# A change to a kernel

A Trainium2 kernel in Tile. Each change is traced through the code before it is run; then its result is given, and at the end why.

## The inputs

From the reference program:

~~~python
D_MODEL = 1024
BATCH = 1
SEQ = 512
DEPTH = 2
N_MIXERS = 2
N_A = (DEPTH + 1) // 2
N_B = DEPTH // 2
M_HEADS = 8
M_QK_DIM = 64
M_V_DIM = D_MODEL // M_HEADS
M_CHUNK = 64
M_F_BIAS_LO = 3.0
M_F_BIAS_HI = 6.0
M_IN_WIDTH = 2 * M_HEADS * M_QK_DIM + 2 * D_MODEL + 4 * M_HEADS
DILATED_GROUPS = ((128, 1), (512, 4), (2048, 16))
N_GROUPS = len(DILATED_GROUPS)
A_HEADS = 8
A_HEAD_DIM = D_MODEL // A_HEADS
A_IN_WIDTH = N_GROUPS * 3 * A_HEADS * A_HEAD_DIM
ROPE_DIM = A_HEAD_DIM // 4
ROPE_THETA = 500000.0
NEG_INF = -1e30
FFN_HIDDEN = -(-(8 * D_MODEL) // (3 * 256)) * 256
PLE_DIM = 256
EPS = 1e-6
kernel_name = "hybrid_mlstm_dilated_attn_encoder"
_first_inputs = setup_inputs
_narrow_inputs = setup_inputs
~~~

The reference program's inputs, by name, type and shape:

~~~text
x: float32 [1, 512, 1024]
p: float32 [2, 1, 512, 256]
positions: int32 [1, 512]
norm_mix: float32 [2, 1024]
a_w_in: float32 [1, 1024, 3104]
a_gate_bias: float32 [1, 32]
a_head_norm: float32 [1, 8, 128]
a_w_out: float32 [1, 1024, 1024]
b_w_in: float32 [1, 1024, 9216]
b_w_out: float32 [1, 1024, 1024]
norm_ffn: float32 [2, 1024]
w_gate: float32 [2, 1024, 2816]
w_up: float32 [2, 1024, 2816]
w_down: float32 [2, 2816, 1024]
norm_ple: float32 [2, 1024]
ple_gate: float32 [2, 1024, 1024]
ple_proj: float32 [2, 256, 1024]
final_norm: float32 [1024]
~~~

## The kernel

This version passes the check below.

~~~python
import math
from contextlib import ExitStack
import numpy as np
import concourse.bass as bass
import concourse.tile as tile
from concourse import mybir
from concourse._compat import with_exitstack
from concourse.masks import make_identity
F32 = mybir.dt.float32
F32R = mybir.dt.float32r
I32 = mybir.dt.int32
AF = mybir.ActivationFunctionType
ALU = mybir.AluOpType
AX = mybir.AxisListType
PSUM = bass.MemoryType.PSUM
DRAM = bass.MemoryType.DRAM
S, D, P = 512, 1024, 128
KT = D // P
NH = 8
FF = 2816
JT = FF // P
EPS = 1e-6
NEG = -1e30
WST = 3
@with_exitstack
def encoder_kernel(
    ctx: ExitStack,
    tc: tile.TileContext,
    x: bass.AP,
    p: bass.AP,
    positions: bass.AP,
    norm_mix: bass.AP,
    a_w_in: bass.AP,
    a_gate_bias: bass.AP,
    a_head_norm: bass.AP,
    a_w_out: bass.AP,
    b_w_in: bass.AP,
    b_w_out: bass.AP,
    norm_ffn: bass.AP,
    w_gate: bass.AP,
    w_up: bass.AP,
    w_down: bass.AP,
    norm_ple: bass.AP,
    ple_gate: bass.AP,
    ple_proj: bass.AP,
    final_norm: bass.AP,
    out: bass.AP,
    stop: str = "",
    dbg=None,
):
    nc = tc.nc
    V, A, G, T = nc.vector, nc.scalar, nc.gpsimd, nc.tensor
    cst = ctx.enter_context(tc.tile_pool(name="cst", bufs=1))
    up = ctx.enter_context(tc.tile_pool(name="up", bufs=1))
    wp = ctx.enter_context(tc.tile_pool(name="wp", bufs=1))
    sm = ctx.enter_context(tc.tile_pool(name="sm", bufs=1))
    pp = ctx.enter_context(tc.tile_pool(name="pp", bufs=1, space=PSUM))
    dr = ctx.enter_context(tc.tile_pool(name="dr", bufs=1, space=DRAM))
    cnt = [0]
    def nm(s):
        cnt[0] += 1
        return f"{s}_{cnt[0]}"
    def ut(shape=(P, S), dt=F32, tag="u", bufs=62):
        return up.tile(list(shape), dt, tag=tag, name=nm(tag), bufs=bufs)
    def small(shape, tag, bufs=2, dt=F32):
        return sm.tile(list(shape), dt, tag=tag, name=nm(tag), bufs=bufs)
    def ps(tag="pj", shape=(P, S), bufs=3):
        return pp.tile(list(shape), F32, tag=tag, name=nm(tag), bufs=bufs)
    def f(t):
        return t.bitcast(F32)
    def a_tile(t, i):
        return t[:, i * P:(i + 1) * P]
    def b_tile(t, r):
        return t[:, r::4]
    def tok_b(t):
        return t.rearrange("p (u r) -> p r u", r=4)
    def b_ord(t):
        return t.rearrange("p (r u) -> p r u", r=4)
    def wload(src, r0, nk, c0, ncol=256):
        stg = wp.tile([P, KT, 256], F32, tag="wst", name=nm("wst"), bufs=WST)
        nc.sync.dma_start(
            stg[:, :nk, :ncol],
            src[r0:r0 + nk * P, c0:c0 + ncol].rearrange("(k p) c -> p k c", p=P))
        return stg
    def wsplit(src, shape, eng=V):
        hi = wp.tile(list(shape), F32R, tag="wh", name=nm("wh"), bufs=3)
        lo = wp.tile(list(shape), F32R, tag="wl", name=nm("wl"), bufs=3)
        A.copy(hi, src)
        eng.tensor_tensor(lo, src, f(hi), op=ALU.subtract)
        return hi, lo
    def wcols(stg, nk, c, eng=V):
        return wsplit(stg[:, :nk, c * P:(c + 1) * P], (P, nk, P), eng)
    def mm3(o, ah, al, bh, bl, start, stop_):
        T.matmul(o, ah, bh, start=start, stop=False)
        T.matmul(o, ah, bl, start=False, stop=False)
        T.matmul(o, al, bh, start=False, stop=stop_)
    ident = cst.tile([P, P], F32, name="ident")
    make_identity(nc, ident)
    ones = cst.tile([P, 1], F32, name="ones")
    V.memset(ones, 1.0)
    warm = small((P, 1), "warm", 1)
    A.copy(warm, ones)
    hT = [cst.tile([P, S], F32, name=f"hT{k}") for k in range(KT)]
    NW_MIX, NW_FFN, NW_PLE, NW_HEAD = 0, 16, 32, 48
    nrow, nrow2 = ut((16, P)), ut((40, P))
    nw = cst.tile([P, 56], F32, name="nw")
    def norm_cols(rows, c0):
        t = ps("s", (P, rows.shape[0]), 3)
        T.transpose(t, rows, ident[:rows.shape[0], :rows.shape[0]])
        V.tensor_copy(nw[:, c0:c0 + rows.shape[0]], t)
    xt = [[None] * 2 for _ in range(4)]
    for hf in range(2):
        for i in range(4):
            if 4 * hf + i == 2:
                nc.sync.dma_start(nrow, norm_mix.rearrange("l (k p) -> (l k) p", p=P))
            t = ut()
            nc.sync.dma_start(t, x[0, i * P:(i + 1) * P, hf * 512:(hf + 1) * 512])
            xt[i][hf] = t
    for idx, src in enumerate((norm_ffn, norm_ple)):
        nc.sync.dma_start(nrow2[16 * idx:16 * idx + 16, :], src.rearrange("l (k p) -> (l k) p", p=P))
    nc.sync.dma_start(nrow2[32:40, :], a_head_norm.rearrange("l k p -> (l k) p"))
    norm_cols(nrow, 0)
    class Norm:
        def __init__(self, wcol):
            self.wcol = wcol
            self.xh, self.xl = [], []
            self.q = None
            self.rcol = None
        def add(self, k, square=True):
            h = hT[k]
            w = nw[:, self.wcol + k:self.wcol + k + 1]
            hi, lo = ut(dt=F32R), ut(dt=F32R)
            A.activation(hi, h, AF.Copy, scale=w)
            V.scalar_tensor_tensor(lo, h, w, f(hi), op0=ALU.mult, op1=ALU.subtract)
            self.xh.append(hi)
            self.xl.append(lo)
            if square:
                self.square(k)
        def square(self, k):
            s = ut()
            A.activation(s, hT[k], AF.Square)
            if self.q is None:
                self.q = s
            else:
                (G if k < KT - 1 else V).tensor_tensor(self.q, self.q, s, op=ALU.add)
        def stats(self, btiles=False):
            sp = ps("s", (P, 8), 3)
            for i in range(4):
                T.matmul(sp[:, i:i + 1], a_tile(self.q, i), ones, start=True, stop=True)
                if btiles:
                    T.matmul(sp[:, 4 + i:5 + i], b_tile(self.q, i), ones, start=True, stop=True)
            self.rcol = rsqrt_cols(sp[:, :8 if btiles else 4], 8 if btiles else 4, 1.0 / D)
        def bcast(self, by_pe=False):
            if by_pe:
                bp = ps("s", (P, S), 3)
                for i in range(4):
                    T.matmul(bp[:, i * P:(i + 1) * P], self.rcol[:, i:i + 1].to_broadcast([P, P]), ident,
                             start=True, stop=True)
                self.rB = ut()
                V.tensor_copy(self.rB, bp)
                return
            d = dr.tile([S], F32, tag="rbd", name=nm("rbd"), bufs=2)
            nc.sync.dma_start(d.rearrange("(i p) -> p i", p=P), self.rcol[:, 0:4])
            self.rB = ut()
            nc.sync.dma_start(self.rB, d.partition_broadcast(P))
        def ra(self, i):
            return self.rcol[:, i:i + 1]
        def rb(self, r):
            return self.rcol[:, 4 + r:5 + r]
    nhalf = cst.tile([P, 8], F32, name="nhalf")
    G.memset(nhalf, -0.5)
    def rsqrt_cols(src, n, scale):
        ms = small((P, n), f"ms{n}")
        V.tensor_scalar(ms, src, scale, EPS, op0=ALU.mult, op1=ALU.add)
        r = small((P, n), f"rs{n}")
        t = small((P, n), f"rt{n}")
        G.tensor_tensor(r, ms, nhalf[:, :n], op=ALU.pow)
        G.tensor_tensor(t, r, r, op=ALU.mult)
        G.tensor_tensor(t, t, ms, op=ALU.mult)
        G.tensor_scalar(t, t, -0.5, 1.5, op0=ALU.mult, op1=ALU.add)
        G.tensor_tensor(r, r, t, op=ALU.mult)
        return r
    ssx = small((P, 2, 4), "ssx", 1)
    for hf in range(2):
        for i in range(4):
            t = ut()
            A.activation(t, xt[i][hf], AF.Square, accum_out=ssx[:, hf, i:i + 1])
    def done(tiles):
        for k, t in enumerate(tiles):
            nc.sync.dma_start(dbg[k * P:(k + 1) * P, :], t)
    NROW = 40
    keep = ut((NROW, S))
    G.memset(keep, 1.0)
    G.memset(keep[0:8].rearrange("p (i t) -> p i t", i=4)[:, :, 0:1], 0.0)
    G.memset(keep[32:40].rearrange("p (i t) -> p i t", i=4)[:, :, 127:128], 0.0)
    m = ut((NROW, S))
    c = ut((NROW, S))
    G.memset(m, 0.0)
    G.memset(c, 0.0)
    gs = cst.tile([NROW, 3, 4], F32, name="gs")
    G.memset(gs, 0.0)
    bm = ut()
    G.memset(bm, 0.0)
    n = Norm(NW_MIX)
    for k in range(KT):
        tp = ps("s", (P, S), 3)
        for r in range(4):
            T.transpose(tp[:, r * P:(r + 1) * P],
                        xt[r][k // 4][:, (k % 4) * P:(k % 4 + 1) * P], ident)
        V.tensor_copy(hT[k], tp)
        n.add(k, False)
        if k == 3:
            V.tensor_tensor(ssx[:, 0], ssx[:, 0], ssx[:, 1], op=ALU.add)
            n.rcol = rsqrt_cols(ssx[:, 0], 4, 1.0 / D)
    a_in = a_w_in[0]
    gsm = small((P, KT, 4, 8), "gsm", 1)
    nc.scalar.dma_start(gsm.rearrange("p k b c -> p k (b c)"),
                        a_in[:, 3072:3104].rearrange("(k p) c -> p k c", p=P))
    gst = wp.tile([P, KT, 256], F32, tag="wst", name="gst", bufs=WST)
    G.memset(gst[:, :, :P], 0.0)
    G.tensor_copy(gst[:, :, :P].rearrange("p k (b c) -> p k b c", b=4)[:, :, :, 0:8], gsm)
    gbias = cst.tile([NROW, 2], F32, name="gbias")
    G.memset(gbias, 0.0)
    for e in range(4):
        g0 = 32 * (e % 2)
        nc.scalar.dma_start(gbias[g0:g0 + 8, e // 2:e // 2 + 1],
                            a_gate_bias[:, 8 * e:8 * e + 8].rearrange("a e -> e a"))
    gh, gl = wcols(gst, KT, 0)
    gp = ps()
    for k in range(KT):
        mm3(gp, gh[:, k], gl[:, k], n.xh[k], n.xl[k], k == 0, k == KT - 1)
    n.bcast(by_pe=True)
    ig = ut((NROW, S))
    zf = ut((NROW, S))
    V.tensor_tensor(ig, gp[0:NROW], n.rB[0:NROW], op=ALU.mult)
    V.tensor_tensor(zf, gp[64:64 + NROW], n.rB[64:64 + NROW], op=ALU.mult)
    V.tensor_scalar(ig, ig, gbias[:, 0:1], None, op0=ALU.add)
    lf = ut((NROW, S))
    A.activation(lf, zf, AF.Abs, bias=gbias[:, 1:2])
    A.activation(lf, lf, AF.Exp, scale=-1.0)
    A.activation(lf, lf, AF.Ln, bias=1.0)
    V.tensor_scalar(zf, zf, gbias[:, 1:2], 0.0, op0=ALU.add, op1=ALU.min)
    V.tensor_tensor(lf, zf, lf, op=ALU.subtract)
    V.tensor_tensor_scan(c[0:8], keep[0:8], lf[0:8], 0.0, ALU.mult, ALU.add)
    V.tensor_tensor_scan(c[32:40, ::-1], keep[32:40, ::-1], lf[32:40, ::-1], 0.0, ALU.mult, ALU.add)
    V.tensor_tensor_scan(m[0:8], lf[0:8], ig[0:8], 0.0, ALU.add, ALU.max)
    V.tensor_tensor_scan(m[32:40, ::-1], lf[32:40, ::-1], ig[32:40, ::-1], 0.0, ALU.add, ALU.max)
    arow = ut((NROW, S))
    V.tensor_tensor(arow, c, m, op=ALU.subtract)
    ad = dr.tile([16, S], F32, name="ad")
    nc.sync.dma_start(ad[0:8], arow[0:8])
    nc.sync.dma_start(ad[8:16], arow[32:40])
    V.tensor_tensor(bm[0:NROW], ig, c, op=ALU.subtract)
    A.activation(bm[64:64 + NROW], m, AF.Exp, scale=-1.0)
    c4 = c.rearrange("p (i t) -> p i t", i=4)
    V.tensor_copy(gs[0:8, 0, :], c4[0:8, :, 127])
    V.tensor_copy(gs[32:40, 0, :], c4[32:40, :, 0])
    V.tensor_tensor(gs[0:8, 1, 0:3], gs[0:8, 0, 0:3], gs[0:8, 0, 1:4], op=ALU.add)
    V.tensor_tensor(gs[0:8, 2, 0:2], gs[0:8, 1, 0:2], gs[0:8, 0, 2:4], op=ALU.add)
    V.tensor_tensor(gs[32:40, 1, 1:4], gs[32:40, 0, 1:4], gs[32:40, 0, 0:3], op=ALU.add)
    V.tensor_tensor(gs[32:40, 2, 2:4], gs[32:40, 1, 2:4], gs[32:40, 0, 0:2], op=ALU.add)
    gx = ut((NROW, 12, NROW))
    V.tensor_tensor(gx, ident[:NROW, :NROW].unsqueeze(1).to_broadcast([NROW, 12, NROW]),
                    gs.rearrange("p d i -> p (d i)").unsqueeze(2).to_broadcast([NROW, 12, NROW]), op=ALU.mult)
    bcol = cst.tile([P, 5, 4, NROW], F32, name="bcol")
    amask = cst.tile([P, 2, P], F32, name="amask")
    G.memset(amask, 0.0)
    for d, sg in ((0, 1), (1, -1)):
        G.affine_select(out=amask[:, d, :], in_=amask[:, d, :], pattern=[[sg, P]], compare_op=ALU.is_ge,
                        fill=NEG, base=0, channel_multiplier=-sg)
    def rowload(src, c0, eng=V):
        stg = wload(src, 0, KT, c0)
        return [wsplit(stg[:, 4 * e:4 * e + 4, :], (P, 4, 256), eng) for e in range(2)]
    def rowproj(src, c0, xsl, evict, halves=None):
        halves = halves or rowload(src, c0)
        for i in range(4):
            o = ps("pj", (P, 256), 3)
            for k in range(KT):
                wh, wl = halves[k // 4]
                mm3(o, xsl(n.xh[k], i), xsl(n.xl[k], i), wh[:, k % 4], wl[:, k % 4], k == 0, k == KT - 1)
            evict(o, i)
    def pair_proj(pr):
        stg = wp.tile([P, KT, 256], F32, tag="wst", name=nm("wst"), bufs=WST)
        for e in range(2):
            nc.sync.dma_start(stg[:, :, e * P:(e + 1) * P],
                              a_in[:, 512 * e + P * pr:512 * e + P * pr + P].rearrange("(k p) c -> p k c", p=P))
        qk = []
        for e in range(2):
            wh, wl = wcols(stg, KT, e, V if pr else G)
            o = ps()
            for k in range(KT):
                mm3(o, wh[:, k], wl[:, k], n.xh[k], n.xl[k], k == 0, k == KT - 1)
            t = ut()
            V.tensor_tensor(t, o, n.rB, op=ALU.mult)
            for hh in range(2):
                own, oth = (slice(64 * g, 64 * g + 64) for g in (hh, 1 - hh))
                if e == 0:
                    hi, lo = ut(dt=F32R), ut(dt=F32R)
                    A.activation(hi[own], t[own], AF.Copy, scale=0.125)
                    A.activation(hi[oth], t[own], AF.Copy, scale=0.125)
                    V.scalar_tensor_tensor(lo[own], t[own], 0.125, f(hi[own]), op0=ALU.mult, op1=ALU.subtract)
                    V.scalar_tensor_tensor(lo[oth], t[own], 0.125, f(hi[own]), op0=ALU.mult, op1=ALU.subtract)
                    qk.append((hi, lo))
                else:
                    st = ut(dt=F32R)
                    A.copy(st[own], t[own])
                    V.tensor_tensor(st[oth], t[own], f(st[own]), op=ALU.subtract)
                    qk.append(st)
        vt = [ut((P, 2, P + 1)) for _ in range(4)]
        for i in range(4):
            G.memset(vt[i][:, :, P:P + 1], 1.0)
        rowproj(a_in, D + 256 * pr, a_tile, lambda o, i: A.activation(
            vt[i][:, :, 0:P], o.rearrange("p (h d) -> p h d", h=2), AF.Copy, scale=n.ra(i)),
            rowload(a_in, D + 256 * pr, V if pr else G))
        return qk, vt
    def gate_proj(pr):
        og = [ut((P, 2, 256)) for _ in range(2)]
        def o_evict(o, i):
            t = og[i // 2][:, i % 2]
            A.activation(t, o, AF.Sigmoid, scale=n.ra(i))
        rowproj(a_in, 2 * D + 256 * pr, a_tile, o_evict)
        return og
    late = {}
    def bcast_rows(h):
        rows = []
        for d in range(2):
            ab = ut()
            nc.sync.dma_start(ab, ad[8 * d + h].partition_broadcast(P))
            rows.append(ab.rearrange("p (i q) -> p i q", i=4))
        return rows
    mh, ml = [], []
    def mlstm_pair(pr, qk, vt):
        hs = [ut() for _ in range(2)]
        ssq = small((P, 2, 4), "ssq", 4)
        def weigh(hh):
            h = 2 * pr + hh
            rows = bcast_rows(h)
            (qh, ql), k = qk[hh], qk[2 + hh]
            pt = [[None] * 4, [None] * 4]
            for s in range(4):
                sp = ps("s", (P, S), 3)
                T.matmul(sp, k[:, s * P:(s + 1) * P], qh, start=True, stop=False)
                T.matmul(sp, k[:, s * P:(s + 1) * P], ql, start=False, stop=True)
                for d in range(2):
                    w = ut()
                    w4 = w.rearrange("p (i q) -> p i q", i=4)
                    e = 32 * d + h
                    late["pool"] = G.tensor_tensor(w4[:, s], rows[d][:, s], amask[:, d, :], op=ALU.add)
                    n_ = 3 - s if d == 0 else s
                    if n_:
                        js = slice(s + 1, 4) if d == 0 else slice(0, s)
                        g = bcol[:, 1:1 + n_, s, e] if d == 0 else bcol[:, n_:0:-1, s, e]
                        G.tensor_tensor(w4[:, js], rows[d][:, js], g.unsqueeze(2).to_broadcast([P, n_, P]), op=ALU.add)
                    lo, hi = (s * P, S) if d == 0 else (0, (s + 1) * P)
                    A.activation(w[:, lo:hi], w[:, lo:hi], AF.Exp, bias=bcol[:, 0, s, e:e + 1])
                    V.tensor_tensor(w[:, lo:hi], w[:, lo:hi], sp[:, lo:hi], op=ALU.mult)
                    pt[d][s] = w
            return pt
        def values_of(hh, pt):
            h = 2 * pr + hh
            for j in range(4):
                o = ps("o", (P, 2, P + 1), 2)
                for d in range(2):
                    ks = list(range(0, j + 1)) if d == 0 else list(range(j, 4))
                    for s in ks:
                        T.matmul(o[:, d, :], pt[d][s][:, j * P:(j + 1) * P], vt[s][:, hh, :],
                                 start=s == ks[0], stop=s == ks[-1])
                den = small((P, 2), "den", 4)
                V.scalar_tensor_tensor(den, o[:, :, P], -1.0, bcol[:, 4, j, h::32], op0=ALU.mult, op1=ALU.max)
                V.tensor_tensor(den, o[:, :, P], den, op=ALU.max)
                V.reciprocal(den, den)
                dst = hs[hh][:, j * P:(j + 1) * P]
                A.activation(dst, o[:, 0, 0:P], AF.Copy, scale=den[:, 0:1])
                V.scalar_tensor_tensor(dst, o[:, 1, 0:P], den[:, 1:2], dst, op0=ALU.mult, op1=ALU.add)
                sq = small((P, P), "sq", 2)
                A.activation(sq, dst, AF.Square, accum_out=ssq[:, hh, j:j + 1])
        pts = [weigh(0), weigh(1)]
        for hh in range(2):
            values_of(hh, pts[hh])
        return hs, ssq
    def finish_pair(pr, hs, ssq, og):
        rn = rsqrt_cols(ssq.rearrange("p h i -> p (h i)"), 8, 1.0 / P)
        for hh in range(2):
            h = 2 * pr + hh
            tp = ps("s", (P, S), 3)
            for j in range(4):
                dst = hs[hh][:, j * P:(j + 1) * P]
                V.scalar_tensor_tensor(dst, dst, rn[:, 4 * hh + j:4 * hh + j + 1],
                                       og[j // 2][:, j % 2, hh * P:hh * P + P], op0=ALU.mult, op1=ALU.mult)
                T.transpose(a_tile(tp, j), dst, ident)
            w = nw[:, NW_HEAD + h:NW_HEAD + h + 1]
            hi, lo = ut(dt=F32R), ut(dt=F32R)
            A.activation(hi, tp, AF.Copy, scale=w)
            V.scalar_tensor_tensor(lo, tp, w, f(hi), op0=ALU.mult, op1=ALU.subtract)
            mh.append(hi)
            ml.append(lo)
    first = pair_proj(0)
    norm_cols(nrow2, 16)
    bp = ps("s", (P, 4, P), 3)
    for i in range(4):
        T.transpose(bp[:, i, :], bm[:, i * P:(i + 1) * P], ident)
    A.copy(bcol[:, 0], bp[:, :, 0:NROW])
    A.copy(bcol[:, 4], bp[:, :, 64:64 + NROW])
    gb = ps("s", (P, 3, 4 * NROW), 3)
    T.matmul(gb.rearrange("p d e -> p (d e)"), ones[:NROW].to_broadcast([NROW, P]),
             gx.rearrange("p a b -> p (a b)"), start=True, stop=True)
    V.tensor_copy(bcol[:, 1:4].rearrange("p d i e -> p (d i e)"), gb.rearrange("p d e -> p (d e)"))
    cells = [mlstm_pair(pr, *(pair_proj(pr) if pr else first)) for pr in range(4)]
    ogs = [gate_proj(0)]
    for pr in range(4):
        if pr < 3:
            ogs.append(gate_proj(pr + 1))
        finish_pair(pr, *cells[pr], ogs[pr])
    def colproj(src, xh, xl, nk, evict, ncols):
        for c2 in range(ncols // 256):
            o = [ps(), ps()]
            for k0 in range(0, nk, KT):
                kn = min(KT, nk - k0)
                st = wload(src, k0 * P, kn, 256 * c2)
                for cc in range(2):
                    wh, wl = wcols(st, kn, cc)
                    for k in range(kn):
                        mm3(o[cc], wh[:, k], wl[:, k], xh[k0 + k], xl[k0 + k],
                            k0 + k == 0, k0 + k == nk - 1)
                    if k0 + kn == nk:
                        evict(o[cc], 2 * c2 + cc)
    def residual(nxt):
        def ev(o, k):
            V.tensor_tensor(hT[k], o, hT[k], op=ALU.add)
            nxt.add(k)
        return ev
    nf = Norm(NW_FFN)
    colproj(a_w_out[0], mh, ml, KT, residual(nf), D)
    if stop == "mix0":
        return done(hT)
    nf.stats()
    nf.bcast()
    def ffn(l, n, nxt, rows=True):
        ah, al = [], []
        for j2 in range(JT // 2):
            sg = wload(w_gate[l], 0, KT, 256 * j2)
            su = wload(w_up[l], 0, KT, 256 * j2)
            for cc in range(2):
                og_ = ps()
                wh, wl = wcols(sg, KT, cc)
                for k in range(KT):
                    mm3(og_, wh[:, k], wl[:, k], n.xh[k], n.xl[k], k == 0, k == KT - 1)
                gt = ut()
                V.tensor_tensor(gt, og_, n.rB, op=ALU.mult)
                A.activation(gt, gt, AF.Silu)
                ou = ps("o", (P, S), 2)
                wh, wl = wcols(su, KT, cc)
                for k in range(KT):
                    mm3(ou, wh[:, k], wl[:, k], n.xh[k], n.xl[k], k == 0, k == KT - 1)
                u = ut()
                V.tensor_tensor(u, ou, n.rB, op=ALU.mult)
                V.tensor_tensor(u, u, gt, op=ALU.mult)
                hi, lo = ut(dt=F32R), ut(dt=F32R)
                A.copy(hi, u)
                V.tensor_tensor(lo, u, f(hi), op=ALU.subtract)
                ah.append(hi)
                al.append(lo)
        pt = ple_in(l)
        colproj(w_down[l], ah, al, JT, residual(nxt), D)
        if rows:
            nxt.stats()
            nxt.bcast()
        return pt
    def ple_in(l):
        rows = []
        for r in range(4):
            t = ut((P, 256))
            nc.sync.dma_start(t, p[l, 0, r * P:(r + 1) * P, :])
            rows.append(t)
        ph, pl = [], []
        for k in range(2):
            tp = ps("s", (P, S), 3)
            for r in range(4):
                T.transpose(tp[:, r * P:(r + 1) * P], rows[r][:, k * P:(k + 1) * P], ident)
            hi, lo = ut(dt=F32R), ut(dt=F32R)
            A.copy(hi, tp)
            V.tensor_tensor(lo, tp, f(hi), op=ALU.subtract)
            ph.append(hi)
            pl.append(lo)
        return ph, pl
    def ple(l, n, nxt, pt):
        ph, pl = pt
        pend = {}
        def ev(o, k):
            t = ut()
            V.tensor_tensor(t, o, n.rB, op=ALU.mult)
            A.activation(t, t, AF.Sigmoid)
            c2, cc = k // 2, k % 2
            if cc == 0:
                pend["w"] = wload(ple_proj[l], 0, 2, 256 * c2)
            wh, wl = wcols(pend["w"], 2, cc)
            o2 = ps("s", (P, S), 3)
            for kk in range(2):
                mm3(o2, wh[:, kk], wl[:, kk], ph[kk], pl[kk], kk == 0, kk == 1)
            V.tensor_tensor(t, t, o2, op=ALU.mult)
            V.tensor_tensor(hT[k], t, hT[k], op=ALU.add)
            nxt.add(k)
        colproj(ple_gate[l], n.xh, n.xl, KT, ev, D)
        nxt.stats(btiles=True)
        nxt.bcast()
    with tc.issue_after(late["pool"].ins):
        ROPE = 32
        inv = (500000.0 ** (-np.arange(0, ROPE, 2, dtype=np.float64) / ROPE)).astype(np.float32)
        frow = small((1, 32), "frow", 1)
        for e in range(16):
            G.memset(frow[:, e::16], float(inv[e]))
        fps = ps("s", (32, 1), 3)
        T.matmul(fps, frow, ones[0:1, :], start=True, stop=True)
        fcol = small((32, 1), "fcol", 1)
        V.tensor_copy(fcol, fps)
        pi = ut((32, S), I32)
        nc.gpsimd.dma_start(pi, positions[0].partition_broadcast(32))
        ang = ut((32, S))
        V.tensor_copy(ang, pi)
        V.tensor_scalar(ang, ang, fcol, None, op0=ALU.mult)
        MAGIC = 1.5 * 2.0 ** 23
        C1 = 6.28125
        C2 = float(np.float32(np.round((2 * math.pi - C1) * 2 ** 21) / 2 ** 21))
        C3 = float(np.float32(2 * math.pi - C1 - C2))
        sgn = cst.tile([32, 1], F32, name="sgn")
        G.memset(sgn, 1.0)
        G.memset(sgn[0:16], -1.0)
        def trig(t, shift):
            kq = ut((32, S))
            V.tensor_scalar(kq, ang, 1.0 / (2 * math.pi), shift / (2 * math.pi), op0=ALU.mult, op1=ALU.add)
            V.tensor_scalar(kq, kq, MAGIC, None, op0=ALU.add)
            V.tensor_scalar(kq, kq, -MAGIC, None, op0=ALU.add)
            V.scalar_tensor_tensor(t, kq, -C1, ang, op0=ALU.mult, op1=ALU.add)
            V.scalar_tensor_tensor(t, kq, -C2, t, op0=ALU.mult, op1=ALU.add)
            V.scalar_tensor_tensor(t, kq, -C3, t, op0=ALU.mult, op1=ALU.add)
            if shift:
                V.tensor_scalar(t, t, shift, None, op0=ALU.add)
            lim = 3.1415925
            V.tensor_scalar(t, t, lim, -lim, op0=ALU.min, op1=ALU.max)
            A.activation(t, t, AF.Sin)
        RS = cst.tile([32, S], F32, name="RS")
        RC = cst.tile([P, S], F32, name="RC")
        trig(RS, 0.0)
        trig(RC[0:32], math.pi / 2)
        gA = cst.tile([P, 3, 2, P], F32, name="gA")
        G.memset(gA, 0.0)
        for e in range(3):
            blk = gA[:, e, 0]
            G.affine_select(out=blk, in_=blk, pattern=[[1, P]], compare_op=ALU.is_ge,
                            fill=NEG, base=64, channel_multiplier=-1)
            G.affine_select(out=blk, in_=blk, pattern=[[-1, P]], compare_op=ALU.is_ge,
                            fill=NEG, base=64, channel_multiplier=1)
            lf_, rt_ = gA[:, e, 1, 64:P], gA[:, e, 1, 0:64]
            if e == 0:
                G.memset(lf_, NEG)
            else:
                G.affine_select(out=lf_, in_=lf_, pattern=[[1, 64]], compare_op=ALU.is_ge,
                                fill=NEG, base=0, channel_multiplier=-1)
            if e == 2:
                G.memset(rt_, NEG)
            else:
                G.affine_select(out=rt_, in_=rt_, pattern=[[-1, 64]], compare_op=ALU.is_ge,
                                fill=NEG, base=64 - P, channel_multiplier=1)
        gB = cst.tile([P, 2, P], F32, name="gB")
        G.tensor_copy(gB[:, 0], gA[:, 0, 0])
        cls = small((4, P), "cls", 1)
        G.memset(cls, 1.0)
        G.affine_select(out=cls, in_=cls, pattern=[[0, 32], [1, 4]], compare_op=ALU.is_equal,
                        fill=0.0, base=0, channel_multiplier=-1)
        cps = ps("s", (P, P), 3)
        T.matmul(cps, cls, cls, start=True, stop=True)
        V.tensor_scalar(gB[:, 1], cps, -NEG, NEG, op0=ALU.mult, op1=ALU.add)
    def swap(src, nq, to_b):
        d = dr.tile([S, nq], F32, tag=f"swd{nq}", name=nm("swd"), bufs=3)
        va = d.rearrange("(i p) q -> p i q", p=P)
        vb = d.rearrange("(u r) q -> u r q", r=4)
        o = small((P, 4, nq), f"swo{nq}", 3)
        nc.sync.dma_start(va if to_b else vb, src)
        nc.sync.dma_start(o, vb if to_b else va)
        return o
    npl = Norm(NW_PLE)
    pt = ffn(0, nf, npl)
    if stop == "ffn0":
        return done(hT)
    n1 = Norm(NW_MIX + 8)
    ple(0, npl, n1, pt)
    if stop == "ple0":
        return done(hT)
    n = n1
    rB = n.rB
    V.scalar_tensor_tensor(RS, RS, sgn, rB[0:32], op0=ALU.mult, op1=ALU.mult)
    V.tensor_tensor(RC[0:32], RC[0:32], rB[0:32], op=ALU.mult)
    A.copy(RC[32:64], rB[32:64])
    A.copy(RC[64:P], rB[64:P])
    b_in = b_w_in[0]
    SC = P ** -0.5
    def col(g, s, h):
        return ((g * 3 + s) * NH + h) * P
    def rope_evict(o, dst, b_layout):
        view = tok_b if b_layout else (lambda t: t)
        V.tensor_tensor(dst, view(o), view(RC), op=ALU.mult)
        sh = ut((32, S))
        V.stream_shuffle(sh, o[0:32], [(e + 16) % 32 for e in range(32)])
        G.tensor_tensor(sh, sh, RS, op=ALU.mult)
        G.tensor_tensor(dst[0:32], dst[0:32], view(sh), op=ALU.add)
    def values(pr):
        vs = []
        for g in range(3):
            t = [ut((P, 2, 256)) for _ in range(2)]
            scl = n.ra if g == 0 else n.rb
            rowproj(b_in, col(g, 2, 2 * pr), a_tile if g == 0 else b_tile, lambda o, i: A.activation(
                t[i // 2][:, i % 2], o, AF.Copy, scale=scl(i)))
            vs.append([t[i // 2][:, i % 2] for i in range(4)])
        t = [ut((P, 2, 256)) for _ in range(2)]
        side = [t[i // 2][:, i % 2] for i in range(4)]
        for i in range(4):
            if i < 3:
                G.tensor_copy(side[i][0:64], vs[0][i + 1][0:64])
            else:
                G.memset(side[i][0:64], 0.0)
            if i > 0:
                G.tensor_copy(side[i][64:P], vs[0][i - 1][64:P])
            else:
                G.memset(side[i][64:P], 0.0)
        vs.append(side)
        return vs
    def qk_head(h):
        res = {}
        for g in range(3):
            for s in range(2):
                c0 = col(g, s, h)
                stg = wp.tile([P, KT, 256], F32, tag="wst", name=nm("wst"), bufs=WST)
                nc.sync.dma_start(stg[:, :, :P], b_in[:, c0:c0 + P].rearrange("(k p) c -> p k c", p=P))
                wh, wl = wcols(stg, KT, 0)
                o = ps("o", (P, S), 2) if h == 0 and g + s == 1 else ps()
                for k in range(KT):
                    mm3(o, wh[:, k], wl[:, k], n.xh[k], n.xl[k], k == 0, k == KT - 1)
                if g == 0 and s == 1:
                    t = ut()
                    rope_evict(o, t, False)
                    t4 = t.rearrange("p (i t) -> p i t", i=4)
                    kh, kl = ([ut((P, 2, 256), F32R) for _ in range(2)] for _ in range(2))
                    for b, i0, ni, c0, w, i1, c1 in ((0, 0, 2, 0, P, 0, 0), (1, 0, 2, 0, P, 2, 0),
                                                     (0, 0, 2, P, 64, 1, 0), (1, 0, 1, P, 64, 3, 0),
                                                     (0, 1, 1, 192, 64, 0, 64), (1, 0, 2, 192, 64, 1, 64)):
                        d = (slice(None), slice(i0, i0 + ni), slice(c0, c0 + w))
                        z = t4[:, i1:i1 + ni, c1:c1 + w]
                        A.copy(kh[b][d], z)
                        G.tensor_tensor(kl[b][d], z, f(kh[b][d]), op=ALU.subtract)
                    for kk in (kh, kl):
                        G.memset(f(kk[1])[:, 1, P:192], 0.0)
                        G.memset(f(kk[0])[:, 0, 192:256], 0.0)
                    t = (kh, kl)
                elif g == 0:
                    t = ut()
                    rope_evict(o, t, False)
                    hi, lo = ut(dt=F32R), ut(dt=F32R)
                    A.copy(hi, t)
                    V.tensor_tensor(lo, t, f(hi), op=ALU.subtract)
                    t = (hi, lo)
                else:
                    t = ut()
                    rope_evict(o, b_ord(t), True)
                res[g, s] = t
        return res
    def scores(qk):
        pA = [ut((P, 2, 256)) for _ in range(2)]
        pB = [ut((P, 2, 256)) for _ in range(2)]
        mx = small((P, 2, 4), "mx", 2)
        st = small((P, 4, 2), "st", 2)
        dB = small((P, 4), "dB", 2)
        ng = small((P, 2, 4), "ng", 2)
        (qh, ql), (kh, kl) = qk[0, 0], qk[0, 1]
        for i in range(4):
            o = ps("s", (P, 256), 3)
            mm3(o, a_tile(qh, i), a_tile(ql, i), kh[i // 2][:, i % 2], kl[i // 2][:, i % 2], True, True)
            e = 0 if i == 0 else (2 if i == 3 else 1)
            V.tensor_tensor_reduce(pA[i // 2][:, i % 2], o, gA[:, e].rearrange("p s t -> p (s t)"),
                                   1.0, -3e38, ALU.add, ALU.max, mx[:, 0, i:i + 1])
        for r in range(4):
            o = ps("s", (P, 256), 3)
            for g in (1, 2):
                T.matmul(o[:, (g - 1) * P:g * P], qk[g, 0][:, r * P:(r + 1) * P],
                         qk[g, 1][:, r * P:(r + 1) * P], start=True, stop=True)
            V.tensor_tensor_reduce(pB[r // 2][:, r % 2], o, gB.rearrange("p s q -> p (s q)"),
                                   1.0, -3e38, ALU.add, ALU.max, mx[:, 1, r:r + 1])
        V.tensor_scalar(ng, mx, -SC, None, op0=ALU.mult)
        V.tensor_copy(st[:, :, 0], ng[:, 0])
        for i in range(4):
            A.activation(pA[i // 2][:, i % 2], pA[i // 2][:, i % 2], AF.Exp, bias=ng[:, 0, i:i + 1],
                         scale=SC, accum_out=st[:, i, 1:2])
            A.activation(pB[i // 2][:, i % 2], pB[i // 2][:, i % 2], AF.Exp, bias=ng[:, 1, i:i + 1],
                         scale=SC, accum_out=dB[:, i:i + 1])
        so = swap(st, 2, True)
        e2 = small((P, 2, 4), "e2", 2)
        mn = small((P, 4), "mn", 2)
        V.tensor_tensor(mn, so[:, :, 0], ng[:, 1], op=ALU.min)
        V.tensor_tensor(e2[:, 0], so[:, :, 0], mn, op=ALU.subtract)
        V.tensor_tensor(e2[:, 1], ng[:, 1], mn, op=ALU.subtract)
        A.activation(e2, e2, AF.Exp, scale=-1.0)
        dn = small((P, 2, 4), "dn", 2)
        V.tensor_tensor(dn[:, 0], e2[:, 0], so[:, :, 1], op=ALU.mult)
        V.tensor_tensor(dn[:, 1], e2[:, 1], dB, op=ALU.mult)
        V.tensor_tensor(dn[:, 0], dn[:, 0], dn[:, 1], op=ALU.add)
        V.reciprocal(dn[:, 0], dn[:, 0])
        V.tensor_tensor(e2, e2, dn[:, 0:1].to_broadcast([P, 2, 4]), op=ALU.mult)
        sa = swap(e2[:, 0].unsqueeze(2), 1, False)
        aA = sa[:, :, 0]
        for b in range(2):
            V.tensor_tensor(pA[b], pA[b], aA[:, 2 * b:2 * b + 2].unsqueeze(2).to_broadcast([P, 2, 256]),
                            op=ALU.mult)
            V.tensor_tensor(pB[b], pB[b], e2[:, 1, 2 * b:2 * b + 2].unsqueeze(2).to_broadcast([P, 2, 256]),
                            op=ALU.mult)
        return pA, pB
    def attend(pr, probs, vs):
        o = [ps("o", (P, S), 2) for _ in range(2)]
        def turned(e, bi):
            src, sel = probs[e][bi // 2], bi % 2
            tp = ps("s", (P, S), 3)
            for i in range(4):
                T.transpose(tp[:, i * P:(i + 1) * P], src[i // 2][:, i % 2, sel * P:(sel + 1) * P], ident)
            pt = ut()
            if bi % 2:
                V.tensor_copy(pt, tp)
            else:
                A.copy(pt, tp)
            return pt
        def product(e, bi, pt):
            vv = vs[(0, 3, 1, 2)[bi]]
            for i in range(4):
                T.matmul(a_tile(o[e], i) if bi < 2 else b_tile(o[e], i), vv[i][:, e * P:(e + 1) * P],
                         pt[:, i * P:(i + 1) * P], start=bi == 0 and i == 0, stop=bi == 3 and i == 3,
                         skip_group_check=True)
        todo = []
        for bi in range(4):
            for e in range(2):
                todo.append((e, bi, turned(e, bi)))
                if len(todo) > 3:
                    product(*todo.pop(0))
        for t in todo:
            product(*t)
        for e in range(2):
            hi, lo = ut(dt=F32R), ut(dt=F32R)
            A.copy(hi, o[e])
            V.tensor_tensor(lo, o[e], f(hi), op=ALU.subtract)
            mh.append(hi)
            ml.append(lo)
    mh, ml = [], []
    for pr in range(NH // 2):
        qks = [qk_head(2 * pr + e) for e in range(2)]
        pr_ = [scores(qk) for qk in qks]
        vs = values(pr)
        attend(pr, pr_, vs)
    nf = Norm(NW_FFN + 8)
    colproj(b_w_out[0], mh, ml, KT, residual(nf), D)
    if stop == "mix1":
        return done(hT)
    nf.stats()
    nf.bcast()
    npl = Norm(NW_PLE + 8)
    pt = ffn(1, nf, npl, rows=False)
    if stop == "ffn1":
        return done(hT)
    n = npl
    ph, pl = pt
    fnb = []
    for hf in range(2):
        t = ut()
        nc.sync.dma_start(t, final_norm[hf * 512:(hf + 1) * 512].partition_broadcast(P))
        fnb.append(t)
    def rows_load(src, r0, nk, hf):
        stg = wp.tile([P, 4, 512], F32, tag="wst", name=nm("wst"), bufs=WST)
        nc.sync.dma_start(stg[:, :nk], src[r0:r0 + nk * P, hf * 512:(hf + 1) * 512].rearrange("(k p) c -> p k c", p=P))
        return stg[:, :nk]
    def pair_split(src):
        hi, lo = wsplit(src, (P, 2, 512))
        return [(hi[:, k], lo[:, k]) for k in range(2)]
    def tile_split(src, nk):
        parts = []
        for k in range(nk):
            hi, lo = ut(dt=F32R), ut(dt=F32R)
            A.copy(hi, src[:, k])
            V.tensor_tensor(lo, src[:, k], f(hi), op=ALU.subtract)
            parts.append((hi, lo))
        return parts
    pw = [pair_split(rows_load(ple_proj[1], 0, 2, 0))]
    st = [rows_load(ple_gate[1], 512 * e, 4, 0) for e in range(2)]
    gw = [pair_split(st[0][:, 0:2]) + pair_split(st[0][:, 2:4]) + tile_split(st[1], 4)]
    ss = small((P, 4, 3), "ss", 1)
    mss = small((P, 4), "mslast", 1)
    hs = [[] for _ in range(4)]
    for hf in range(2):
        for i in range(4):
            ms, hh = mss[:, i:i + 1], hs[i]
            parts = 2 if hf == 1 and i == 3 else 1
            w = 512 // parts
            o2 = ps("s", (P, S), 3)
            for k in range(2):
                mm3(o2, a_tile(ph[k], i), a_tile(pl[k], i), *pw[hf][k], k == 0, k == 1)
            tp = ps("o", (P, S), 2)
            o = [ps("pj", (P, w), 3) for _ in range(parts)]
            t, sq = ut(), ut()
            def turn():
                for k in range(4):
                    T.transpose(tp[:, k * P:(k + 1) * P], a_tile(hT[4 * hf + k], i), ident)
            if parts == 2:
                turn()
            for c in range(parts):
                for k in range(KT):
                    if k == KT - 1 and parts == 1:
                        turn()
                    wh, wl = gw[hf][k]
                    cs = slice(w * c, w * c + w)
                    mm3(o[c], a_tile(n.xh[k], i), a_tile(n.xl[k], i), wh[:, cs], wl[:, cs], k == 0, k == KT - 1)
            if n.rcol is None:
                n.stats()
            for c in range(parts):
                cs = slice(w * c, w * c + w)
                A.activation(t[:, cs], o[c], AF.Sigmoid, scale=n.ra(i))
                V.tensor_tensor(t[:, cs], t[:, cs], o2[:, cs], op=ALU.mult)
                V.tensor_tensor(t[:, cs], t[:, cs], tp[:, cs], op=ALU.add)
                e = hf + c
                A.activation(sq[:, cs], t[:, cs], AF.Square, accum_out=ss[:, i, e:e + 1])
                V.tensor_scalar(ms, ss[:, i, e:e + 1], ms if e else D * EPS, None, op0=ALU.add)
            V.tensor_tensor(t, t, fnb[hf], op=ALU.mult)
            hh.append(t)
            if hf == 0:
                if i == 0:
                    pw.append(tile_split(rows_load(ple_proj[1], 0, 2, 1), 2))
                    gw.append([])
                    for e in range(2):
                        gw[1] += tile_split(rows_load(ple_gate[1], 512 * e, 4, 1), 4)
                continue
            r, nt = small((P, 1), "rlast", 2), small((P, 1), "ntlast", 2)
            G.tensor_tensor(r, ms, nhalf[:, 0:1], op=ALU.pow)
            V.tensor_scalar(nt, r, r, ms, op0=ALU.mult, op1=ALU.mult)
            V.tensor_scalar(nt, nt, -0.5 * 32, 1.5 * 32, op0=ALU.mult, op1=ALU.add)
            V.tensor_tensor(r, r, nt, op=ALU.mult)
            for e in range(2):
                if e:
                    V.tensor_scalar(hh[e], hh[e], r, None, op0=ALU.mult)
                else:
                    A.activation(hh[e], hh[e], AF.Copy, scale=r)
                nc.sync.dma_start(out[0, i * P:(i + 1) * P, e * 512:(e + 1) * 512], hh[e])
_INS = ['x', 'p', 'positions', 'norm_mix', 'a_w_in', 'a_gate_bias', 'a_head_norm', 'a_w_out', 'b_w_in',
        'b_w_out', 'norm_ffn', 'w_gate', 'w_up', 'w_down', 'norm_ple', 'ple_gate', 'ple_proj', 'final_norm']
_OUTS = [((1, 512, 1024), 'float32')]
def kernel(**inputs):
    import numpy as _np
    import concourse.bacc as _bacc
    import concourse.tile as _tile
    from concourse import mybir as _mybir
    from concourse.bass_utils import run_bass_kernel_spmd as _run
    nc = _bacc.Bacc("TRN2", target_bir_lowering=False, num_devices=1)
    arrays, args = {}, []
    for name in _INS:
        a = _np.ascontiguousarray(inputs[name])
        arrays[f"in_{name}_dram"] = a
        args.append(nc.dram_tensor(f"in_{name}_dram", a.shape, _mybir.dt.from_np(a.dtype), kind="ExternalInput").ap())
    for i, (shape, dtype) in enumerate(_OUTS):
        dt = _mybir.dt.from_np(_np.dtype(dtype))
        args.append(nc.dram_tensor(f"out_{i}_dram", shape, dt, kind="ExternalOutput").ap())
    with _tile.TileContext(nc) as tc:
        encoder_kernel(tc, *args)
    r = _run(nc, [arrays], core_ids=[0])
    got = tuple(r.results[0][f"out_{i}_dram"] for i in range(len(_OUTS)))
    return got[0]
~~~

## The check

Each version is built for the chip and then run in the instruction-level simulator with its race detector on. The run must end, and the outputs must be finite and agree with the reference within bounds. A version can fail by a data race, a semaphore race, a deadlock, NaN or inf, wrong values, a read of memory that it has not written, or a refusal by the build. The simulator fills memory that was never written with NaN and refuses most reads of bytes that still belong to an earlier tile. Tile gives a tile its slot at its first write; tiles of one tag take their slots in the order in which the code first writes them, while other ready work may be reordered; a deadlock over slots is found when the kernel is built.

## Change 1, to the kernel above

~~~diff
--- before.py
+++ after.py
@@ -60,7 +60,7 @@
     def nm(s):
         cnt[0] += 1
         return f"{s}_{cnt[0]}"
-    def ut(shape=(P, S), dt=F32, tag="u", bufs=62):
+    def ut(shape=(P, S), dt=F32, tag="u", bufs=61):
         return up.tile(list(shape), dt, tag=tag, name=nm(tag), bufs=bufs)
     def small(shape, tag, bufs=2, dt=F32):
         return sm.tile(list(shape), dt, tag=tag, name=nm(tag), bufs=bufs)
@@ -74,6 +74,8 @@
         return t[:, r::4]
     def tok_b(t):
         return t.rearrange("p (u r) -> p r u", r=4)
+    def tok_a(t):
+        return t.rearrange("p (u r) -> p u r", r=4)
     def b_ord(t):
         return t.rearrange("p (r u) -> p r u", r=4)
     def wload(src, r0, nk, c0, ncol=256):
@@ -121,9 +123,11 @@
     nc.sync.dma_start(nrow2[32:40, :], a_head_norm.rearrange("l k p -> (l k) p"))
     norm_cols(nrow, 0)
     class Norm:
-        def __init__(self, wcol):
+        def __init__(self, wcol, btiles=False):
             self.wcol = wcol
             self.xh, self.xl = [], []
+            self.btiles = btiles
+            self.bh, self.bl = [], []
             self.q = None
             self.rcol = None
         def add(self, k, square=True):
@@ -134,6 +138,12 @@
             V.scalar_tensor_tensor(lo, h, w, f(hi), op0=ALU.mult, op1=ALU.subtract)
             self.xh.append(hi)
             self.xl.append(lo)
+            if self.btiles:
+                bh, bl = ut(dt=F32R), ut(dt=F32R)
+                A.activation(b_ord(bh), tok_b(h), AF.Copy, scale=w)
+                V.scalar_tensor_tensor(b_ord(bl), tok_b(h), w, f(b_ord(bh)), op0=ALU.mult, op1=ALU.subtract)
+                self.bh.append(bh)
+                self.bl.append(bl)
             if square:
                 self.square(k)
         def square(self, k):
@@ -271,13 +281,14 @@
     def rowload(src, c0, eng=V):
         stg = wload(src, 0, KT, c0)
         return [wsplit(stg[:, 4 * e:4 * e + 4, :], (P, 4, 256), eng) for e in range(2)]
-    def rowproj(src, c0, xsl, evict, halves=None):
+    def rowproj(src, c0, evict, halves=None, parts=None):
         halves = halves or rowload(src, c0)
+        xh, xl = parts or (n.xh, n.xl)
         for i in range(4):
             o = ps("pj", (P, 256), 3)
             for k in range(KT):
                 wh, wl = halves[k // 4]
-                mm3(o, xsl(n.xh[k], i), xsl(n.xl[k], i), wh[:, k % 4], wl[:, k % 4], k == 0, k == KT - 1)
+                mm3(o, a_tile(xh[k], i), a_tile(xl[k], i), wh[:, k % 4], wl[:, k % 4], k == 0, k == KT - 1)
             evict(o, i)
     def pair_proj(pr):
         stg = wp.tile([P, KT, 256], F32, tag="wst", name=nm("wst"), bufs=WST)
@@ -309,7 +320,7 @@
         vt = [ut((P, 2, P + 1)) for _ in range(4)]
         for i in range(4):
             G.memset(vt[i][:, :, P:P + 1], 1.0)
-        rowproj(a_in, D + 256 * pr, a_tile, lambda o, i: A.activation(
+        rowproj(a_in, D + 256 * pr, lambda o, i: A.activation(
             vt[i][:, :, 0:P], o.rearrange("p (h d) -> p h d", h=2), AF.Copy, scale=n.ra(i)),
             rowload(a_in, D + 256 * pr, V if pr else G))
         return qk, vt
@@ -318,7 +329,7 @@
         def o_evict(o, i):
             t = og[i // 2][:, i % 2]
             A.activation(t, o, AF.Sigmoid, scale=n.ra(i))
-        rowproj(a_in, 2 * D + 256 * pr, a_tile, o_evict)
+        rowproj(a_in, 2 * D + 256 * pr, o_evict)
         return og
     late = {}
     def bcast_rows(h):
@@ -582,34 +593,57 @@
     pt = ffn(0, nf, npl)
     if stop == "ffn0":
         return done(hT)
-    n1 = Norm(NW_MIX + 8)
+    n1 = Norm(NW_MIX + 8, btiles=True)
     ple(0, npl, n1, pt)
     if stop == "ple0":
         return done(hT)
     n = n1
     rB = n.rB
+    b_in = b_w_in[0]
+    SC = P ** -0.5
+    def col(g, s, h):
+        return ((g * 3 + s) * NH + h) * P
     V.scalar_tensor_tensor(RS, RS, sgn, rB[0:32], op0=ALU.mult, op1=ALU.mult)
     V.tensor_tensor(RC[0:32], RC[0:32], rB[0:32], op=ALU.mult)
     A.copy(RC[32:64], rB[32:64])
     A.copy(RC[64:P], rB[64:P])
-    b_in = b_w_in[0]
-    SC = P ** -0.5
-    def col(g, s, h):
-        return ((g * 3 + s) * NH + h) * P
+    RSb = cst.tile([32, S], F32, name="RSb")
+    RCb = cst.tile([P, S], F32, name="RCb")
+    A.copy(b_ord(RCb), tok_b(RC))
+    G.tensor_copy(b_ord(RSb), tok_b(RS))
+    v0 = []
+    for c in range(2):
+        o = [ps(), ps(), ps(), ps("o", (P, S), 2)]
+        for e in range(2):
+            stg = wp.tile([P, 4, 512], F32, tag="wst", name=nm("wst"), bufs=WST)
+            nc.sync.dma_start(stg, b_in[512 * e:512 * e + 512, col(0, 2, 4 * c):col(0, 2, 4 * c) + 512]
+                              .rearrange("(k p) c -> p k c", p=P))
+            for k2 in range(2):
+                wh, wl = wsplit(stg[:, 2 * k2:2 * k2 + 2], (P, 2, 512))
+                for i in range(4):
+                    for kk in range(2):
+                        k = 4 * e + 2 * k2 + kk
+                        mm3(o[i], a_tile(n.xh[k], i), a_tile(n.xl[k], i), wh[:, kk], wl[:, kk],
+                            k == 0, k == KT - 1)
+        v0.append([])
+        for i in range(4):
+            t = ut()
+            A.activation(t, o[i], AF.Copy, scale=n.ra(i))
+            v0[c].append(t)
     def rope_evict(o, dst, b_layout):
-        view = tok_b if b_layout else (lambda t: t)
-        V.tensor_tensor(dst, view(o), view(RC), op=ALU.mult)
+        to = (lambda t: t) if b_layout else (lambda t: t.rearrange("p (r u) -> p u r", r=4))
+        V.tensor_tensor(dst if b_layout else tok_a(dst), to(o), to(RCb), op=ALU.mult)
         sh = ut((32, S))
         V.stream_shuffle(sh, o[0:32], [(e + 16) % 32 for e in range(32)])
-        G.tensor_tensor(sh, sh, RS, op=ALU.mult)
-        G.tensor_tensor(dst[0:32], dst[0:32], view(sh), op=ALU.add)
+        G.tensor_tensor(sh, sh, RSb, op=ALU.mult)
+        d = dst[0:32]
+        G.tensor_tensor(d if b_layout else tok_a(d), d if b_layout else tok_a(d), to(sh), op=ALU.add)
     def values(pr):
-        vs = []
-        for g in range(3):
+        vs = [[t[:, 256 * (pr % 2):256 * (pr % 2) + 256] for t in v0[pr // 2]]]
+        for g in range(1, 3):
             t = [ut((P, 2, 256)) for _ in range(2)]
-            scl = n.ra if g == 0 else n.rb
-            rowproj(b_in, col(g, 2, 2 * pr), a_tile if g == 0 else b_tile, lambda o, i: A.activation(
-                t[i // 2][:, i % 2], o, AF.Copy, scale=scl(i)))
+            rowproj(b_in, col(g, 2, 2 * pr), lambda o, i: A.activation(
+                t[i // 2][:, i % 2], o, AF.Copy, scale=n.rb(i)), parts=(n.bh, n.bl))
             vs.append([t[i // 2][:, i % 2] for i in range(4)])
         t = [ut((P, 2, 256)) for _ in range(2)]
         side = [t[i // 2][:, i % 2] for i in range(4)]
@@ -634,7 +668,7 @@
                 wh, wl = wcols(stg, KT, 0)
                 o = ps("o", (P, S), 2) if h == 0 and g + s == 1 else ps()
                 for k in range(KT):
-                    mm3(o, wh[:, k], wl[:, k], n.xh[k], n.xl[k], k == 0, k == KT - 1)
+                    mm3(o, wh[:, k], wl[:, k], n.bh[k], n.bl[k], k == 0, k == KT - 1)
                 if g == 0 and s == 1:
                     t = ut()
                     rope_evict(o, t, False)
@@ -660,7 +694,7 @@
                     t = (hi, lo)
                 else:
                     t = ut()
-                    rope_evict(o, b_ord(t), True)
+                    rope_evict(o, t, True)
                 res[g, s] = t
         return res
     def scores(qk):
~~~

### Trace

1. The diff, hunk by hunk.
 - `ut(... bufs=61)`: tag "u" loses one 2048-byte slot.
 - `tok_a`: a new view, "p (u r) -> p u r".
 - `Norm`: a `btiles` flag and lists `bh`, `bl`; `add` may write two more F32R "u" tiles per k.
 - `rowproj`: loses `xsl`, gains `parts`; callers in `pair_proj` and `gate_proj` are adjusted.
 - `n1 = Norm(NW_MIX + 8, btiles=True)`; new `cst` tiles `RSb`, `RCb`.
 - `v0`: group-0 values of all heads, computed once in two 512-column trips; three "pj" banks, one "o" bank, tags wst/wh/wl, eight "u" tiles.
 - `rope_evict`, `values` and `qk_head` move to operands in class order.

2. Does SBUF still hold everything? Per partition, padded to 32 bytes:
 - up: 61 × 2048 = 124928.
 - wp: 3 × 8192 + 3 × 4096 + 3 × 4096 = 49152. The new `[P, 4, 512]` stage is 8192 and the `(P, 2, 512)` split is 4096, so no slot grows.
 - cst: ident 512, ones 32, hT 16384, nw 224, nhalf 32, gs 64, gbias 32, bcol 3200, amask 1024, sgn 32, RS and RC 4096, gA 3072, gB 1024 = 29728; with RSb and RCb, 33824.
 - sm: warm 32, six rsqrt tags 384, ssx 32, gsm 1024, ssq 128, den 128, sq 1024, frow 128, fcol 32, cls 512, swo 192, seven score tags 448, ss 64, mslast 32, rlast and ntlast 128 = 4288.
 
 The sum is 212192. The Trainium skill (SBUF) gives 224 KiB less 16 KiB of descriptor scratch, about 208 KiB or 212992. The remainder is under 800 bytes. It fits, and a 62nd slot would not.

3. Does `rowproj` bind its arguments properly? `pair_proj` passes the lambda as `evict` and `rowload(...)` as `halves`; `gate_proj` passes `o_evict` alone; `values` names `parts`. `parts or (n.xh, n.xl)` gives the old operands under `a_tile`, which both old mLSTM callers used. Closed.

4. Are `bh`, `bl` the right permutation? `A.activation(b_ord(bh), tok_b(h), ...)` writes position r·128+u from token 4u+r, with both views [P, 4, 128]. `a_tile(bh, r)` is thus tokens r, r+4, ..., the old `b_tile(xh, r)`. For r=3, u=127 the source is 511 and the destination 511. `bl` reads `f(b_ord(bh))`, an equal-width bitcast, after `bh` is written. All eight k are appended inside `ple(0)`, before any reader. `values` scales by `n.rb(i)`, present because `nxt.stats(btiles=True)` fills eight columns.

5. Are `RCb` and `RSb` complete and taken after the fold of rB? RC[0:32] is multiplied, [32:64] and [64:P] copied, then `A.copy(b_ord(RCb), tok_b(RC))`. RS takes sgn and rB before `G.tensor_copy(b_ord(RSb), tok_b(RS))`. GpSimd touches only SBUF there. Tile tracks these dependencies. Closed.

6. Does `rope_evict` give the old layouts? With bh as moving operand, column r·128+u of `o` is token 4u+r. For groups 1 and 2, dst, o and RCb are all in class order, as `scores` expects from `r * P:(r + 1) * P`. For group 0, `to` is "p (r u) -> p u r", element (u, r) at r·128+u; `tok_a(dst)` puts it at 4u+r. Token 5 (u=1, r=1) reads column 129 and lands at column 5. The shuffled `sh` is in class order, is multiplied by `RSb`, and is added through `to(sh)` into `tok_a(d)`. Shapes are [32, 128, 4] on all three. The first V op has one PSUM input and one SBUF input, which the skill's PSUM page permits; strides there cost only speed.

7. `v0`, trips c=0 and 1: `col(0, 2, 4c)` is 2048 and 2560, each with 512 columns, heads 4c to 4c+3. Rows are 512e; k = 4e+2k2+kk runs 0 to 7, start on k=0, stop on 7. `mm3` opens with `start` only for the first product. Four groups are open together: could one start clear another's bits? Each `o[i]` is [P, 512] fp32, a full 2 KiB bank, so the groups lie in four separate banks. Banks total s 3 + o 2 + pj 3 = 8. For c=1, pj tiles wait for the c=0 evictions, which need only `n.ra` and fresh "u" tiles. `values(pr)` takes `v0[pr // 2]` columns 256·(pr%2): pr=3 gets heads 6, 7. The `side` copies and `attend` slice these exactly as before.

8. Slots of tag "u" with 61, in the widened stretches. In `ple(0)` the end holds npl xh/xl 16, rB 1, ph/pl 4, n1 parts 32, q 1 = 54, plus t and s = 56. In attention, xh/xl leave after v0, so bh/bl 16 remain. At pr=3: 16 + v0 4 + mh/ml 12 + two heads' qk 20 = 52; head 0's pA, pB make 56, after which its qk tiles go. At pr=1: 16 + 8 + 4 + 20 + 4 = 52. If v0 still held xh at pair 0, it is 32 + 8 + 20 = 60, and v0's matmuls wait on none of the later tiles. Closed.

9. Does the lost slot bite in old code? `ffn`: at the last gate tile, 42 + xh/xl 16 + rB 1 + gt 1 = 60; u follows the last use of xh. Then the w_down `colproj`: ah/al 44, ph/pl 4. After k=4 of `nxt.add`: 44 + 4 + 10 + q 1 = 59; k=5 brings hi 60, lo 61, and `s` would be the 62nd.
 - Can `s` be starved? It needs one of ah/al, which dies only in trip c2=3. That trip's first chunk needs wst, wh, wl and two "pj" banks. The banks are freed by the V add into hT[k], which does not depend on `s`; wh and wl are other tags. The copies on the Scalar engine for that chunk are ready work and may be placed ahead of the slotless `s`. After both cc of chunk 0, ah[0..7] and al[0..7] fall free, and `s` proceeds.
 - This closes only because other ready work may be reordered past a tile awaiting its slot. A strictly ordered Scalar stream would jam there.

10. Other peaks: an mLSTM pair 3 holds 16 + rB 1 + older hs 6 + qk 6 + vt 4 + pt 16 + rows 4 + hs 2 = 55. The final stage holds 16 + q 1 + ph/pl 4 + fnb 2 + 8 + 20 + four t + sq = 56. Both fit in 61.

11. Rebinding `c`, `o`, `t`, `e` at kernel scope: could a closure read them later? `wcols`, `wload`, `rope_evict` and `values` use parameters or their own locals, and the old tile `c` has no later reader. Closed.

12. Weighing. Layouts, banks and bytes close exactly. The riskiest new access is group 0's `tok_a(dst)` with `to(RCb)`, closed by matching (u, r) order on both sides. The remaining risk is the 61-slot ring at `s` for k=5 in `ffn`, possible but resolved by reordering, then the margin of under 800 bytes. The forecast is a pass.

Verdict before the run: it passes the check (chance of passing: 82 in 100).

### Result

The version passed the check.

## Why change 1 passed

A near version deadlocked:

~~~text
DeadlockException: Deadlock detected!
Tile u_753_4389 (needed by I-4390, InstTensorTensor from kernel.py::456) is waiting for a slot of tag 'u' of pool 'up' (bufs=54); all of that tag's slots are held by u_484_2684, u_485_2685, u_489_2719, u_490_2720, u_497_2759, u_498_2760, u_502_2795, u_503_2796, u_510_2835, u_511_2836, u_515_2871, u_516_2872, u_523_2911, u_524_2912, u_528_2947, u_529_2948, u_536_2970, u_556_3132, u_557_3133, u_566_3200, u_567_3201, u_578_3272, u_579_3273, u_588_3340, u_589_3341, u_600_3412, u_601_3413, u_610_3480, u_611_3481, u_622_3552, u_623_3553, u_632_3620, u_633_3621, u_644_3692, u_645_3693, u_654_3760, u_ [cut]
[cut]
~~~

From that version to this one (the hunks that bear on the fault; 10 others are left out):

~~~diff
--- before.py
+++ after.py
@@ -61,5 +61,5 @@
         cnt[0] += 1
         return f"{s}_{cnt[0]}"
-    def ut(shape=(P, S), dt=F32, tag="u", bufs=54):
+    def ut(shape=(P, S), dt=F32, tag="u", bufs=61):
         return up.tile(list(shape), dt, tag=tag, name=nm(tag), bufs=bufs)
     def small(shape, tag, bufs=2, dt=F32):
~~~

The place nearest to breaking is the tag-"u" ring. Each `ffn` pass keeps all of `ah` and `al` until `colproj(w_down[l], ...)`, so the line that keeps it right is `bufs=61`.

The near version differs there with `bufs=54`. Its printed holders fit `ffn`: u_484 to u_529 are 16 `xh`/`xl` tiles, u_536 is `n.rB`, and the pairs from u_556 on step by 10 and 12 names, as `hi, lo` do.

By that stepping the nineteenth tile has `u` = u_753 and `hi` = u_754. At that point 16 + 1 + 36 + `gt` = 54 slots are held. The waiter is likely `V.tensor_tensor(u, ou, n.rB, op=ALU.mult)`. `gt` is freed only after `u` is written, `n.rB` is read by that same write and by later ones, and the other holders are needed by later gate, up and down products, so nothing can move.

With 61, the last gate tile needs 42 + 16 + 1 + 1 = 60. Its `u` follows the last read of `xh`/`xl`, when 16 slots return.

The rule is the slot rule stated with the check; the message shows it. The layout edits hold because in group 0 `to(o)`, `to(RCb)` and `tok_a(dst)` name the same token, and in groups 1 and 2 all three stay in class order.

The trace in hindsight. The forecast was right. Step 9 decided it: its gate-phase count of 60 is the one the near version fails, and recounts exactly. Its later count, 44 + 4 + 10 + 1 = 59 and then `s` as a 62nd tile at k=5, also recounts. The pass settles that open doubt: the build found an order past it, likely by placing the next chunk's `A.copy(hi, src)` first, which is not shown. The byte total 212192 recounts too, and the build accepted it. The layout reasoning of steps 4 to 6 is borne out in the simulator only; nothing ran on a chip.

To carry over. When a change alters `bufs` of a shared tag, count the tiles alive in the stage that hoards results, here `ffn` with its 44 `ah`/`al` tiles, and check that each waiting tile's holders can be freed without it. Then sum the bytes of the pools at the new count.
